# A change to a kernel

A Trainium2 kernel in raw Bass. Each change is traced through the code before it is run; then its result is given, and at the end why.

## The inputs

From the reference program:

~~~python
D_MODEL = 1024
BATCH = 1
SEQ = 512
DEPTH = 2
RW_HEADS = 8
RW_HEAD_DIM = 64
RW_WIDTH = RW_HEADS * RW_HEAD_DIM
RW_DECAY_RANK = 64
RW_ICLR_RANK = 64
RW_GATE_RANK = 128
RW_COLS = 3 * RW_WIDTH + RW_DECAY_RANK + RW_ICLR_RANK + RW_GATE_RANK
RW_GN_EPS = 64e-5
RET_HEADS = 4
RET_QK_DIM = 64
RET_V_DIM = 128
RET_QK_WIDTH = RET_HEADS * RET_QK_DIM
RET_V_WIDTH = RET_HEADS * RET_V_DIM
RET_COLS = 2 * RET_QK_WIDTH + 2 * RET_V_WIDTH
RET_CHUNK = 128
ROPE_BASE = 10000.0
SG_GROUPS = 4
SG_CHUNK = 128
SG_WIDTH = 512
SG_GROUP_DIM = SG_WIDTH // SG_GROUPS
SG_COLS = 2 * SG_WIDTH
N_BRANCH = 3
BRANCH_WIDTH = 512
GATE_COLS = N_BRANCH * D_MODEL
IN_COLS = RW_COLS + RET_COLS + SG_COLS + GATE_COLS
D_FF = 2816
CONV_WIDTH = 3
EPS = 1e-6
N_HEADS = 4
HEAD_DIM = 64
BR_WIDTH = N_HEADS * HEAD_DIM
N_BRANCH_2 = 5
N_MEM = 256
ROPE_THETA = 10000.0
Q_BLOCK = 128
DSA_TOPK_MAX = 256
IDX_HEADS = 4
IDX_DIM = 32
KV_LATENT = 128
NSA_KV_DIM = 64
CMP_LEN = 32
CMP_STRIDE = 16
def setup_inputs(seed=0):
    out = dict(first_inputs(seed))
    for name, value in second_inputs(seed + 1).items():
        if name != "x":
            out[name + "_2"] = value
    return out
def setup_inputs(seed=0):
    import zlib
    import numpy as np
    out = dict(_drawn_inputs(seed))
    spreads = {}
    factors = {'rw_w_up': 8.0,
     'rw_a0': 4.8,
     'rw_k_k': 4.971,
     'rw_k_a': 4.233,
     'rw_lnx_g': 4.426,
     'rw_lnx_b': 8.0,
     'sg_ln_g': 5.07,
     'sg_ln_b': 8.0,
     'ffn_conv_b': 3.88,
     'norm_g_2': 3.821,
     'kv_norm_2': 8.0,
     'nsa_pe_k_2': 8.0,
     'nsa_pe_v_2': 3.962,
     'nsa_wc1_k_2': 2.726,
     'nsa_wc2_k_2': 2.73,
     'mem_norm_2': 8.0,
     'final_norm_2': 2.788}
    for name, (base, spread) in spreads.items():
        noise = np.random.default_rng([zlib.crc32(name.encode()), seed]).standard_normal(out[name].shape)
        drawn = base * np.exp(spread * noise) if base else spread * noise
        out[name] = jnp.asarray(drawn.astype(out[name].dtype))
    for name, factor in factors.items():
        out[name] = (out[name] * factor).astype(out[name].dtype)
    return out
~~~

## The kernel

This version passes the check below. Parts that the changes do not touch are left out, as marked.

~~~python
from contextlib import ExitStack, contextmanager
import numpy as np
import concourse.bass as bass
import concourse.mybir as mybir
F32 = mybir.dt.float32
F32R = mybir.dt.float32r
I32 = mybir.dt.int32
ALU = mybir.AluOpType
ACT = mybir.ActivationFunctionType
AX = mybir.AxisListType
P = 128
T = 512
D = 1024
KD = D // P
DEPTH = 2
CH = 128
NCH = T // CH
# ... lines 18 to 27 left out
    at, out = 0, {}
# ... lines 29 to 69 left out
    half = width // 2
# ... lines 71 to 79 left out
class Own:
    def __init__(self, engine, sem):
        self.engine, self.sem, self.n = engine, sem, 0
    def __call__(self, instruction):
        instruction.then_inc(self.sem, 1)
        self.n += 1
    def settle(self):
        self.engine.wait_ge(self.sem, self.n)
    def tell(self, sem):
        self.settle()
        self.engine.sem_inc(sem, 1)
@contextmanager
def phase(nc, *names):
    with ExitStack() as stack:
        sems = {name: stack.enter_context(nc.semaphore(name)) for name in names}
        with nc.Block() as block:
            yield block, sems
        for sem in sems.values():
            nc.sync.sem_clear(sem)
        nc.all_engine_barrier()
# ... lines 100 to 102 left out
def stream(sp, sems, core, unit, count, blocks=KD, ring=RING, freed="split"):
# ... lines 104 to 130 left out
        mm = block_passes(pe, bank, core, half, k, core.hh[:, k, :], core.hl[:, k, :], k == 0, k == KD - 1)
# ... lines 132 to 172 left out
def low_parts(dve, sems, core, count, first=0):
# ... lines 174 to 191 left out
    low_parts(dve, sems, core, count, first=max(rounds, 1) * RING)
NORM = ["squared", "sum_steps", "rooted", "raw", "h_rounded", "normed"]
def norm_root(act, sems, core, x, tmp, eps, tiles=KD, width=D):
    for k in range(tiles):
        if k >= 4:
            act.wait_ge(sems["sum_steps"], k - 3)
        act.activation(tmp[:, k % 4, :], x[:, k, :], ACT.Square).then_inc(sems["squared"], 1)
    act.wait_ge(sems["sum_steps"], tiles)
    n = x.shape[2]
    act.activation(core.root[:, 0:n], core.banks[7][:, 0:n], ACT.Sqrt, bias=eps, scale=1.0 / width).then_inc(sems["rooted"], 1)
def norm_sum(pe, sems, core, tmp, tiles=KD):
    for k in range(tiles):
        pe.wait_ge(sems["squared"], k + 1)
        n = tmp.shape[2]
        pe.matmul(core.banks[7][:, 0:n], core.ones[:, :], tmp[:, k % 4, :], start=(k == 0), stop=(k == tiles - 1))\
            .then_inc(sems["sum_steps"], 1)
def norm_scale(dve, sems, own, x, root, gain, out, tiles=KD):
    dve.wait_ge(sems["rooted"], 1)
    own(dve.reciprocal(root, root))
    own.settle()
    for k in range(tiles):
        dve.scalar_tensor_tensor(out=out[:, k, :], in0=x[:, k, :], scalar=gain[:, k:k + 1], in1=root,
                                 op0=ALU.mult, op1=ALU.mult).then_inc(sems["normed"], 1)
# ... lines 215 to 219 left out
    dve.wait_ge(sems["rooted"], 1)
# ... lines 221 to 225 left out
            .then_inc(sems["normed"], 1)
    for k in range(KD):
        if k >= 4:
            dve.wait_ge(sems["normed"], k - 3)
# ... lines 230 to 235 left out
def wide(ap, tiles):
    return ap.rearrange("p (a b) -> p a b", a=tiles)
def project_h(nc, core, units, count, out, gain=None, tmp=None, params=()):
    with phase(nc, *LANDED, "projected", "evacuated", "rounded", "split", *NORM, "params", "own") as (block, sems):
        @block.sync
        def _(sp):
            stream(sp, sems, core, units, count)
        @block.scalar
        def _(act):
            for dst, src in params:
                act.dma_start(dst, src).then_inc(sems["params"], 16)
            first_high_parts(act, sems, core)
            if gain is not None:
                norm_root(act, sems, core, core.x, tmp, core.eps[:, 0:1])
                norm_round(act, sems, core, tmp)
            round_and_evacuate(act, sems, core, out, count)
            if params:
                act.wait_ge(sems["params"], 16 * len(params))
        @block.tensor
        def _(pe):
            if gain is not None:
                norm_sum(pe, sems, core, tmp)
                pe.wait_ge(sems["normed"], KD)
            project(pe, sems, core, count)
        @block.vector
        def _(dve):
            if gain is not None:
                low_parts(dve, sems, core, 2, first=0)
                dve.wait_ge(sems["params"], 16 * len(params))
                norm_split(dve, sems, Own(dve, sems["own"]), core, gain, tmp)
                for n in range(2, RING):
                    dve.wait_ge(sems["rounded"], n + 1)
                    low_part(dve, sems, core, (n, KD * P), n % 2)
                low_parts_from(dve, sems, core, count)
            else:
                low_parts(dve, sems, core, count)
def rwkv_prepare(nc, core, b):
    par, small, con, banks = core.par, core.small, core.con, core.banks
# ... lines 274 to 284 left out
            own = Own(dve, sems["own"])
# ... lines 286 to 354 left out
            own = Own(act, sems["own_act"])
# ... lines 356 to 358 left out
            own.tell(sems["hidden"])
# ... lines 360 to 389 left out
            pe.wait_ge(sems["hidden"], 1)
# ... lines 391 to 404 left out
def rwkv_scan(nc, core, b, y):
    con, banks, ident = core.con, core.banks, core.ident
# ... lines 407 to 411 left out
        at = CONST1["level"] + l * P
        return con[:, at:at + P].rearrange("p (o t) -> p o t", o=1).to_broadcast([P, 4, P])
    def token_major(h, m):
        return slice(m * P + h * 64, m * P + h * 64 + 64)
    with phase(nc, "tok_mm", "tok_out", "pair_mm", "pair_out", "level_ready", "x_mm", "x_out", "inv_mm", "inv_out",
               "mix_mm", "mix_out", "u_mm", "u_out", "y_mm", "y_out", "state_mm", "scaled", "own",
               "own_act") as (block, sems):
        @block.vector
        def _(dve):
            own = Own(dve, sems["own"])
# ... lines 422 to 461 left out
        def _(pool):
            for c in range(NCH):
                for l in range(1, 7):
                    for h in range(2):
                        n = (c * 6 + l - 1) * 2 + h
                        w = b["work"][h]
                        if l == 1:
                            pool.wait_ge(sems["pair_out"], (2 * c + h) * 5 + 1)
                        if n >= 2:
                            pool.wait_ge(sems["x_mm"], n - 1)
                        pool.tensor_tensor(w["levelT"][:, :, :], w["negNT"][:, :, :], level(l), ALU.mult)\
                            .then_inc(sems["level_ready"], 1)
        @block.scalar
        def _(act):
            own = Own(act, sems["own_act"])
# ... lines 477 to 493 left out
        def _(pe):
            for c in range(NCH):
# ... lines 496 to 502 left out
                for h in range(2):
                    n = 2 * c + h
                    def pairs(index, left, right):
# ... lines 506 to 512 left out
                        for m in range(4):
                            lo = 64 * h
# ... lines 515 to 548 left out
                for h in range(2):
                    w, lo = b["work"][h], 64 * h
# ... lines 551 to 562 left out
                for h in range(2):
                    pe.wait_ge(sems["u_out"], 2 * c + h + 1)
                    w, lo = b["work"][h], 64 * h
# ... lines 566 to 577 left out
def rwkv_finish(nc, core, b, y):
    par, con, banks = core.par, core.con, core.banks
    centred, squares, root = b["E"], b["B"], b["G"]
# ... lines 581 to 583 left out
        def _(pe):
            for m in range(4):
                pe.matmul(banks[m][:, :], head, y[:, m, :], start=True, stop=True).then_inc(sems["mean_mm"], 1)
            for m in range(4):
                pe.wait_ge(sems["centred"], m + 1)
                pe.matmul(banks[4 + m][:, :], head, squares[:, m, :], start=True, stop=True).then_inc(sems["var_mm"], 1)
        @block.scalar
        def _(act):
            for m in range(4):
                act.wait_ge(sems["var_mm"], m + 1)
                act.activation(root[:, m, :], banks[4 + m][:, :], ACT.Sqrt, bias=core.eps[:, 1:2], scale=1.0 / 64)\
                    .then_inc(sems["rooted"], 1)
        @block.vector
        def _(dve):
            own = Own(dve, sems["own"])
# ... lines 599 to 604 left out
            dve.wait_ge(sems["rooted"], 4)
# ... lines 606 to 615 left out
            own(dve.tensor_tensor(y[:, :, :], centred[:, :, :], b["D"][:, :, :], ALU.mult))
            own.settle()
def retention(nc, core, b, y):
    con, banks, ident = core.con, core.banks, core.ident
# ... lines 620 to 624 left out
    with phase(nc, "rot_mm", "rotated", "k_mm", "k_out", "v_mm", "v_out", "score_mm", "score_out", "kv_mm", "state_ready",
               "y_mm", "y_out", "squared", "summed", "rooted", "gated", "own", "own_act") as (block, sems):
        @block.tensor
        def _(pe):
            rot = table("rot", P)
            for i in range(4):
                src = q if i < 2 else k
                pe.matmul(banks[i][:, :], rot, src[:, i % 2, :], start=True, stop=True).then_inc(sems["rot_mm"], 1)
# ... lines 633 to 655 left out
            for c in range(NCH):
# ... lines 657 to 661 left out
                if c < NCH - 1:
                    for h in range(4):
                        m, lo = h // 2, 64 * (h % 2)
# ... lines 665 to 672 left out
                for half in range(2):
                    for m in range(2):
                        h, lo = 2 * m + half, 64 * half
# ... lines 676 to 684 left out
                pe.wait_ge(sems["squared"], h + 1)
# ... lines 686 to 701 left out
                    .then_inc(sems["rooted"], 1)
        @block.vector
        def _(dve):
            own = Own(dve, sems["own"])
            scale = 64 ** -0.5
# ... lines 707 to 709 left out
                dve.wait_ge(sems["rot_mm"], i + 1)
# ... lines 711 to 739 left out
            dve.wait_ge(sems["rooted"], 4)
            own(dve.reciprocal(b["root"][:, :, :], b["root"][:, :, :]))
            own.settle()
            own(dve.tensor_tensor(y[:, :, :], y[:, :, :], b["root"][:, :, :], ALU.mult))
# ... lines 744 to 747 left out
def spatial_gate(nc, core, b, y):
    con, par, small, banks, ident = core.con, core.par, core.small, core.banks, core.ident
    u, v = b["p_rs"][:, 12:16, :], b["p_rs"][:, 16:20, :]
    squares, root, ws, vt = b["tmp"], b["root"], b["ws"], b["vt"]
    with phase(nc, "activated", "mean_mm", "squared", "var_mm", "rooted", "normed", "t_mm", "t_out", "masked", "mix_mm",
               "own", "own_act") as (block, sems):
        @block.scalar
        def _(act):
            act.activation(v, v, ACT.Gelu).then_inc(sems["activated"], 1)
            act.activation(u, u, ACT.Gelu).then_inc(sems["activated"], 1)
            act.wait_ge(sems["var_mm"], 1)
            act.activation(root[:, 0, :], banks[1][:, :], ACT.Sqrt, bias=core.eps[:, 0:1], scale=1.0 / 512)\
                .then_inc(sems["rooted"], 1)
            for c in range(NCH):
                act.wait_ge(sems["t_mm"], c + 1)
                act.copy(vt[:, c, :], banks[2 + c % 2][:, :]).then_inc(sems["t_out"], 1)
        @block.vector
        def _(dve):
            own = Own(dve, sems["own"])
# ... lines 767 to 775 left out
            for m in range(4):
                dve.tensor_tensor(squares[:, m, :], v[:, m, :], v[:, m, :], ALU.mult).then_inc(sems["squared"], 1)
            dve.wait_ge(sems["rooted"], 1)
# ... lines 779 to 788 left out
            own.tell(sems["normed"])
# ... lines 790 to 795 left out
        def _(pe):
# ... lines 797 to 800 left out
            for m in range(4):
                pe.wait_ge(sems["squared"], m + 1)
                mm = pe.matmul(banks[1][:, :], core.ones[:, :], squares[:, m, :], start=(m == 0), stop=(m == 3))
            mm.then_inc(sems["var_mm"], 1)
            pe.wait_ge(sems["normed"], 1)
# ... lines 806 to 813 left out
            for g in range(4):
                at = SMALL1["sg_b"] + g * P
                bias = small[0:1, at:at + P].rearrange("p (o i) -> p o i", o=1).to_broadcast([1, NCH, P])
# ... lines 817 to 821 left out
def merge(nc, core, layer, units, ys, highs, lows, blocks, merged, gate, part):
    n_br = len(ys)
    banks = core.banks
    width = (KD + blocks) * P
    pair = 2 * n_br
    with phase(nc, *LANDED, "landed4", "projected", "rounded", "split", "gated", "taken", "added", "y_rounded",
# ... lines 828 to 830 left out
        def _(sp):
            def load(n, s):
                sp.dma_start(slot(core, s, width), units[layer * (KD * n_br) + n]).then_inc(sems[names[s]], 16)
            for s in range(n_br):
                load(s, s)
            with sp.Fori(1, KD) as d:
                for s in range(n_br):
                    sp.wait_ge(sems["split"], (d - 1) * n_br + (s + 1))
                    load(d * n_br + s, s)
# ... lines 840 to 886 left out
        def _(dve):
# ... lines 888 to 890 left out
            def unit(u, base, d, added, ahead=True):
# ... lines 892 to 900 left out
                if s:
                    dve.wait_ge(sems["taken"], base + (u + 1))
                    dve.tensor_tensor(merged[:, d, :], merged[:, d, :], part[:, u % 2, :], ALU.add).then_inc(sems["added"], 1)
# ... lines 904 to 918 left out
def add_projection(nc, core, layer, units, src, high, low, blocks, parts):
    x, banks = core.x, core.banks
    count = KD * parts
    with phase(nc, *LANDED, "projected", "rounded", "split", "src_rounded", "src_split", "added") as (block, sems):
        @block.sync
        def _(sp):
            stream(sp, sems, core, lambda n: units[layer * count + n], count, blocks)
        @block.tensor
        def _(pe):
            for n in range(count):
                d, half = n // parts, n % parts
                pe.wait_ge(sems["split"], n + 1)
                if d >= 4:
                    pe.wait_ge(sems["added"], d - 3)
                for k in range(blocks):
                    t = half * blocks + k
                    if d == 0 and src is not None:
                        pe.wait_ge(sems["src_split"], t + 1)
                    mm = block_passes(pe, banks[d % 4][:, :], core, n % 2, k, high[:, t, :], low[:, t, :], t == 0,
                                      t == parts * blocks - 1)
                mm.then_inc(sems["projected"], 1)
        @block.scalar
        def _(act):
            for n in range(count):
                act.wait_ge(sems[LANDED[n % RING]], 16 * (n // RING + 1))
                if n >= 2:
                    act.wait_ge(sems["projected"], n - 1)
                high_part(act, sems, core, (n % RING, blocks * P), n % 2)
                if n < parts and src is not None:
                    for k in range(n * blocks, (n + 1) * blocks):
                        source_high(act, src[:, k, :], high[:, k, :], sems["src_rounded"])
# ... lines 950 to 964 left out
def ffn_up(nc, core, layer, units, conv, high, low, tmp):
    par, banks = core.par, core.banks
    count = 2 * FFN_TILES
    with phase(nc, *LANDED, "projected", "evacuated", "rounded", "split", *NORM, "tapped", "silu", "own",
               "product", "f_rounded", "f_split") as (block, sems):
        @block.sync
        def _(sp):
            stream(sp, sems, core, lambda n: units[layer * count + n], count)
        @block.tensor
        def _(pe):
            norm_sum(pe, sems, core, tmp)
            pe.wait_ge(sems["normed"], KD)
            project(pe, sems, core, count)
# ... lines 978 to 981 left out
        def _(act):
            first_high_parts(act, sems, core)
            norm_root(act, sems, core, core.x, tmp, core.eps[:, 0:1])
# ... lines 985 to 1008 left out
        def _(dve):
            own = Own(dve, sems["own"])
# ... lines 1011 to 1015 left out
            norm_split(dve, sems, own, core, par[:, PAR1["norm2"]:PAR1["norm2"] + 8], tmp)
# ... lines 1017 to 1040 left out
def final_norm(nc, core, gain, out):
    core.count += 1
    with nc.sbuf_tensor(f"final_tmp{core.count}", [P, 4, T], F32) as tmp, phase(nc, *NORM, "own") as (block, sems):
        @block.tensor
        def _(pe):
            norm_sum(pe, sems, core, tmp)
        @block.scalar
        def _(act):
            norm_root(act, sems, core, core.x, tmp, core.eps[:, 0:1])
        @block.vector
        def _(dve):
            norm_scale(dve, sems, Own(dve, sems["own"]), core.x, core.root[:, :], gain, out)
            dve.wait_ge(sems["normed"], KD)
@contextmanager
def split_weights(nc, core, blocks=KD):
    core.count = core.count + 1
# ... lines 1057 to 1059 left out
def block1_layer(nc, core, layer, w):
    with ExitStack() as outer:
        def buf(stack, name, shape, dt=F32):
            return stack.enter_context(nc.sbuf_tensor(name, [P] + shape, dt))
        core.small, core.con = buf(outer, "small1_sb", [NSMALL1]), buf(outer, "con1_sb", [NCONST1])
        core.ident = core.con[:, CONST1["ident"]:CONST1["ident"] + P]
        core.hh, core.hl = buf(outer, "h_high1", [KD, T], F32R), buf(outer, "h_low1", [KD, T], F32R)
        y_rw = buf(outer, "y_rw", [4, T])
        with ExitStack() as stack:
            b = {"p_rw": buf(stack, "p_rw", [RW_TILES, T + 1])}
            with split_weights(nc, core), nc.sbuf_tensor("norm_tmp1", [P, 4, T], F32) as tmp:
# ... lines 1071 to 1112 left out
        merged, gate, part = y_rs, y_rw[:, 0:2, :], y_rw[:, 2:4, :]
# ... lines 1114 to 1128 left out
    L, _, n = w.shape
# ... lines 1130 to 1159 left out
TILES2 = {name: i for i, name in enumerate((
# ... lines 1161 to 1169 left out
N_MEM = 256
CMP_LEN, CMP_STRIDE = 32, 16
# ... lines 1172 to 1176 left out
PAR2, NPAR2 = offsets([("norm", 8), ("kv_norm", 1), ("fox_b", 4), ("mem_norm", 8)])
# ... lines 1178 to 1186 left out
    at = np.arange(896)[None, :] - 384
# ... lines 1188 to 1206 left out
def rope_tables(nc, core, con, tables, positions):
    turn = 2 * np.pi
# ... lines 1209 to 1211 left out
    with phase(nc, "loaded", "reduced", "own") as (block, sems), \
# ... lines 1213 to 1215 left out
        def _(sp):
            sp.dma_start(whole[:, :], positions.to_broadcast([P, T])).then_inc(sems["loaded"], 16)
        @block.vector
        def _(dve):
            own = Own(dve, sems["own"])
# ... lines 1221 to 1227 left out
            for n in range(4):
# ... lines 1229 to 1236 left out
                for part in (high, middle, low):
                    own(dve.scalar_tensor_tensor(out=a, in0=turns[:, :], scalar=-part, in1=a, op0=ALU.mult, op1=ALU.add))
                    own.settle()
                if quarter:
                    own(dve.tensor_scalar(a, a, float(np.pi / 2), None, ALU.add))
                    own.settle()
                for test, by in ((ALU.is_gt, -1.0), (ALU.is_lt, 1.0)):
                    own(dve.tensor_scalar(turns[:, :], a, -by * float(np.pi), by * turn, test, ALU.mult))
                    own.settle()
                    own(dve.tensor_tensor(a, a, turns[:, :], ALU.add))
                    own.settle()
                own(dve.tensor_scalar(a, a, 3.1415925, -3.1415925, ALU.min, ALU.max))
                own.settle()
            own.tell(sems["reduced"])
        @block.scalar
# ... lines 1252 to 1307 stand in the diff
    def table(name, n):
        return con[:, CONST2[name]:CONST2[name] + n]
    rot64, rot32 = table("rot64", P), table("rot32", P)
    ckv, ka = p[:, tl["ckv"], :], b["dsa_k"]
    turning = [(p[:, tl[n], :], rot64, 0, P) for n in ("dsa_q", "dsa_q1", "nsa_q", "nsa_q1", "ks", "kw")]
    turning += [(p[:, tl[n], :], rot32, 2, P) for n in ("idx_q", "idx_k")]
    turning += [(p[:, tl["kc_vc"], :], rot64, 0, 64)]
# ... lines 1315 to 1334 stand in the diff
                        pe.matmul(banks[3 + m][:, :], small[:, at:at + P], ckv, start=True, stop=True)\
# ... lines 1336 to 1358 stand in the diff
                    .then_inc(sems["hid_turned"], 1)
            pe.wait_ge(sems["hid_out"], 2)
            pe.matmul(banks[4][:, 0:N_CMP], small[:, SMALL2["w2_k"]:SMALL2["w2_k"] + P], b["hidden"][:, 0, 0:N_CMP],
                      start=True, stop=True)
# ... lines 1363 to 1368 stand in the diff
            mm.then_inc(sems["cum_mm"], 1)
# ... lines 1370 to 1386 stand in the diff
            own(act.activation(fa[:, :, :], fa[:, :, :], ACT.Exp, scale=-1.0))
            own.settle()
            own(act.activation(fa[:, :, :], fa[:, :, :], ACT.Ln, bias=core.ones[:, 0:1]))
            own.tell(sems["f_exped"])
            own(act.activation(b["tm_s"][:, :, NSA_G:NSA_G + 12], b["tm_s"][:, :, NSA_G:NSA_G + 12], ACT.Sigmoid))
# ... lines 1392 to 1397 stand in the diff
                    .then_inc(sems["hid_silu"], 1)
            act.wait_ge(sems["cmp_mm"], 1)
            own(act.copy(b["cmp_k"][:, :], banks[4][:, 0:N_CMP]))
            own(act.copy(b["cmp_v"][:, :], banks[4][0:N_CMP, 64:128]))
            own.settle()
# ... lines 1403 to 1408 stand in the diff
            dve.wait_ge(sems["ckv_rooted"], 1)
            own(dve.reciprocal(core.root[:, :], core.root[:, :]))
            own.settle()
            own(dve.scalar_tensor_tensor(out=ckv, in0=ckv, scalar=par[:, PAR2["kv_norm"]:PAR2["kv_norm"] + 1],
# ... lines 1413 to 1418 stand in the diff
                s = b["turn"][:, n % 2, :]
                own(dve.tensor_tensor(s[0:rows, :], banks[n % 2][0:rows, :], tables[0:rows, at + 1, :], ALU.mult))
                own(dve.tensor_tensor(x[0:rows, :], x[0:rows, :], tables[0:rows, at, :], ALU.mult))
                own.settle()
                own(dve.tensor_tensor(x[0:rows, :], x[0:rows, :], s[0:rows, :], ALU.add))
                own.tell(sems["turned"])
            x = p[:, tl["kc_vc"], :]
            windows = bass.AP(tensor=x.tensor, offset=x.offset, ap=[list(x.ap[0]), [1, CMP_LEN], [CMP_STRIDE, N_CMP]])
            pos = small[:, SMALL2["pe"]:SMALL2["pe"] + CMP_LEN].rearrange("p (j o) -> p j o", o=1)
            own(dve.tensor_tensor(placed[:, 0:CMP_LEN * N_CMP].rearrange("p (j n) -> p j n", j=CMP_LEN), windows,
                                  pos.to_broadcast([P, CMP_LEN, N_CMP]), ALU.add))
            own.tell(sems["placed"])
# ... lines 1431 to 1433 left out
            own.tell(sems["f_logged"])
            for half in range(2):
                dve.wait_ge(sems["hid_turned"], half + 1)
                dve.tensor_copy(b["hidden"][:, half, 0:N_CMP], banks[5 + half][:, 0:N_CMP]).then_inc(sems["hid_out"], 1)
# ... lines 1438 to 1441 left out
def index_scores(nc, core, b, p):
    con, banks, rel, score = b["con"], core.banks, b["rel"], b["bias"]
    qi, ki = p[:, TILES2["idx_q"], :], p[:, TILES2["idx_k"], :]
    def causal(i):
        at = CONST2["causal"] + 384 - i * P
        return con[:, at:at + (i + 1) * P]
    with phase(nc, "rel_mm", "rel_out", "weighted", "own") as (block, sems):
        @block.tensor
        def _(pe):
            for i in range(1, 4):
                for h in range(4):
                    n = 4 * (i - 1) + h
                    if i > 1:
                        pe.wait_ge(sems["rel_out"], n - 3)
                    pe.matmul(banks[h][:, 0:(i + 1) * P], qi[32 * h:32 * h + 32, i * P:(i + 1) * P],
                              ki[32 * h:32 * h + 32, 0:(i + 1) * P], start=True, stop=True).then_inc(sems["rel_mm"], 1)
        @block.scalar
        def _(act):
            for i in range(1, 4):
                for h in range(4):
                    n = 4 * (i - 1) + h
                    act.wait_ge(sems["rel_mm"], n + 1)
                    if i > 1:
                        act.wait_ge(sems["weighted"], n - 3)
                    act.activation(rel[:, h, 0:(i + 1) * P], banks[h][:, 0:(i + 1) * P], ACT.Relu).then_inc(sems["rel_out"], 1)
        @block.vector
        def _(dve):
            own = Own(dve, sems["own"])
# ... lines 1470 to 1486 left out
def attention(nc, core, b, parts):
    banks, ident = core.banks, core.ident2
# ... lines 1489 to 1491 left out
    for n, part in enumerate(parts):
# ... lines 1493 to 1501 left out
    with phase(nc, "logit_mm", "masked", "exped", "ready", "t_mm0", "t_mm1", "t_out0", "t_out1", "pv_mm", "y_out", "own",
               "ranked", "replaced", "inverted", "scaled") as (block, sems):
        @block.tensor
        def _(pe):
            def logits(n, i):
                if not has(n):
                    return
                part = parts[n]
# ... lines 1510 to 1531 left out
            def values(n):
                if not has(n):
                    return
                part = parts[n]
# ... lines 1536 to 1538 left out
                lo = part["lo"]
# ... lines 1540 to 1558 left out
        def _(act):
# ... lines 1560 to 1565 left out
            def evacuate(n, j):
                if has_block(n, j):
                    rows, first = parts[n]["blocks"][j]
                    act.wait_ge(sems["t_mm0"], count[n, j][1])
                    act.copy(turned[0:rows, n % 2, j, first * P:], banks[4][0:rows, first * P:]).then_inc(sems["t_out0"], 1)
# ... lines 1571 to 1584 left out
        def _(dve):
            own = Own(dve, sems["own"])
            def mask(n, i):
                if not has(n):
                    return
                part = parts[n]
# ... lines 1591 to 1600 left out
            def normalise(n):
                if not has(n):
                    return
                part = parts[n]
# ... lines 1605 to 1612 left out
                own.tell(sems["inverted"])
# ... lines 1614 to 1616 left out
                own.tell(sems["ready"])
# ... lines 1618 to 1622 left out
            def output(n):
                if has(n) and parts[n]["last"]:
                    part = parts[n]
                    dve.wait_ge(sems["pv_mm"], n + 1)
                    lo, done = part["lo"], sum(m < n for m in outs)
                    dve.tensor_tensor(part["out"], banks[6 + done % 2][lo:lo + 64, :], part["z"], ALU.mult).then_inc(sems["y_out"], 1)
# ... lines 1629 to 1660 left out
def stick_breaking(nc, core, b, p):
    con, banks = b["con"], core.banks
    tl = TILES2
    width = [T - j * P for j in range(4)]
    at = [sum(width[:j]) for j in range(5)]
# ... lines 1666 to 1670 left out
    with phase(nc, "z_mm", "z_out", "logged", "soft", "cum_mm", "less", "weights", "pv_mm", "y_out", "own", "own_act") as (block, sems):
        @block.tensor
        def _(pe):
            def logits(h):
                m, lo = h // 2, 64 * (h % 2)
# ... lines 1676 to 1682 left out
            for h in range(4):
                m, lo = h // 2, 64 * (h % 2)
# ... lines 1685 to 1705 left out
        def _(act):
            own = Own(act, sems["own_act"])
            def whole(buf, h):
                return buf[:, h % 2, 0:at[4]]
            def logarithm(h):
                if h >= 2:
                    act.wait_ge(sems["pv_mm"], h - 1)
                for j in range(4):
# ... lines 1714 to 1716 left out
                    own.tell(sems["z_out"])
                own(act.activation(whole(soft, h), whole(soft, h), ACT.Exp, scale=-1.0))
                own.settle()
                act.activation(whole(soft, h), whole(soft, h), ACT.Ln, bias=core.ones[:, 0:1]).then_inc(sems["logged"], 1)
# ... lines 1721 to 1727 left out
        def _(dve):
            own = Own(dve, sems["own"])
            def softplus(h):
# ... lines 1731 to 1738 left out
                own.tell(sems["soft"])
# ... lines 1740 to 1744 left out
            for h in range(4):
# ... lines 1746 to 1750 left out
                own.tell(sems["less"])
# ... lines 1752 to 1754 left out
                m, lo = h // 2, 64 * (h % 2)
# ... lines 1756 to 1768 left out
def block2_layer(nc, core, layer, w, con, tables):
    with ExitStack() as outer:
        def buf(stack, name, shape, dt=F32, rows=P):
            return stack.enter_context(nc.sbuf_tensor(name, [rows] + shape, dt))
        tl = TILES2
        queries = buf(outer, "queries", [Q_TILES, T])
        core.hh, core.hl = buf(outer, "h_high3", [KD, T], F32R), buf(outer, "h_low3", [KD, T], F32R)
        inner = outer.enter_context(ExitStack())
        others = buf(inner, "others", [IN2_TILES - Q_TILES, T])
        p = TwoBuffers(queries, others)
        with split_weights(nc, core), nc.sbuf_tensor("norm_tmp3", [P, 4, T], F32) as tmp:
            project_h(nc, core, lambda n: w["in2"][layer * IN2_TILES + n], IN2_TILES,
                      ((Q_TILES, lambda n: queries[:, n, :]), (IN2_TILES, lambda n: others[:, n - Q_TILES, :])),
# ... lines 1782 to 1801 stand in the diff
                b["z"] = core.ring[:, 0:2560].rearrange("p (h n) -> p h n", h=2)
                b["soft"] = core.ring[:, 2560:5120].rearrange("p (h n) -> p h n", h=2)
                stick_breaking(nc, core, b, p)
                b["bias"] = core.ring[:, 8 * T:12 * T].rearrange("p (i s) -> p i s", i=4)
                b["top"] = buf(scratch, "top", [4, 8])
                with ExitStack() as temporary:
                    b["rel"] = buf(temporary, "rel", [4, T])
                    index_scores(nc, core, b, p)
                b["probs"] = [buf(scratch, f"probs{n}", [4, T]) for n in range(2)] + [p[:, tl["sb_k"]:tl["sb_k"] + 4, :]]
                b["probsT"] = core.ring[:, 0:8 * T].rearrange("p (a j t) -> p a j t", a=2, j=4)
                def causal(i):
                    at = CONST2["causal"] + 384 - i * P
                    return con[:, at:at + (i + 1) * P]
# ... lines 1815 to 1817 left out
                def part(name, h, k, values, mask, keys=grow, blocks=triangle, extra=None, row=None, first=True, last=True):
                    m, lo = h // 2, 64 * (h % 2)
# ... lines 1820 to 1855 left out
        merged, gate, part = queries[:, 0:KD, :], queries[:, KD:KD + 2, :], queries[:, KD + 2:KD + 4, :]
# ... lines 1857 to 1863 left out
def layout2(i):
    w = i["w_in_2"]
    at, c = 0, {}
# ... lines 1867 to 1881 left out
    wm = i["w_mem_kv_2"]
    a["wm2"] = np.concatenate([by_tiles(wm[:, :, 0:256], KD).reshape(DEPTH, 2, P, KD * P).transpose(0, 2, 1, 3)
                               .reshape(DEPTH, P, -1), rows(wm[:, :, 256:], KD)], 2)
# ... lines 1885 to 1892 left out
    w1 = [i[n].reshape(DEPTH, CMP_LEN, 64, P).transpose(0, 2, 1, 3) for n in ("nsa_wc1_k_2", "nsa_wc1_v_2")]
# ... lines 1894 to 1896 left out
def program(nc, w, positions, out, blocks=(1, 2)):
    core = Core()
    with ExitStack() as stack:
        def buf(ctx, name, shape):
            return ctx.enter_context(nc.sbuf_tensor(name, [P] + shape, F32))
        core.x, core.ring = buf(stack, "x", [KD, T]), buf(stack, "ring", [RING_COLUMNS])
        core.count = 0
        core.root, core.ones, core.eps, core.tiny = (buf(stack, "root", [T]), buf(stack, "ones", [P]), buf(stack, "eps", [2]),
                                                     buf(stack, "tiny", [64]))
        core.banks = [stack.enter_context(nc.psum_tensor(f"bank{n}", [P, T], F32)) for n in range(8)]
        gains = buf(stack, "gains", [2 * KD])
        with ExitStack() as ctx:
            core.par = buf(ctx, "par1_sb", [NPAR1])
            with phase(nc, "loaded") as (block, sems):
                @block.sync
                def _(sp):
                    for dst, src in ((core.x[:, :, :], w["x"]), (gains[:, :], w["gains"])):
                        sp.dma_start(dst, src).then_inc(sems["loaded"], 16)
                    sp.wait_ge(sems["loaded"], 32)
                @block.vector
                def _(dve):
                    dve.memset(core.ones[:, :], 1.0)
                    dve.memset(core.eps[:, 0:1], EPS)
                    dve.memset(core.eps[:, 1:2], GN_EPS)
# ... lines 1921 to 1924 left out
        if 2 in blocks:
            with ExitStack() as ctx:
# ... lines 1927 to 1929 left out
                with phase(nc, "loaded") as (block, sems):
                    @block.sync
                    def _(sp):
                        sp.dma_start(con[:, :], w["con2"]).then_inc(sems["loaded"], 16)
                        sp.wait_ge(sems["loaded"], 16)
                    @block.vector
                    def _(dve):
                        dve.memset(core.zeros[:, :], 0.0)
# ... lines 1938 to 1941 left out
        with phase(nc, "stored") as (block, sems):
            @block.sync
            def _(sp):
                sp.dma_start(out, core.x[:, :, :]).then_inc(sems["stored"], 16)
                sp.wait_ge(sems["stored"], 16)
# ... lines 1947 to 1963 left out
~~~

## The check

Each version is built for the chip and then run in the instruction-level simulator with its race detector on. The run must end, and the outputs must be finite and agree with the reference within bounds. A version can fail by a data race, a semaphore race, a deadlock, NaN or inf, wrong values, a read of memory that it has not written, or a refusal by the build. The simulator fills memory that was never written with NaN and refuses most reads of bytes that still belong to an earlier tile.

## Change 1, to the kernel above

~~~diff
--- before.py
+++ after.py
@@ -1252,56 +1252,6 @@
         def _(act):
             act.wait_ge(sems["reduced"], 1)
             act.activation(tables[:, :, :], angle[:, :, :], ACT.Sin)
-def token_major(nc, core, layer, w, b, p):
-    banks, par, tl = core.banks, core.par, TILES2
-    mem, memh, wm = b["mem"], b["memh"], core.ring
-    with phase(nc, "mem_landed", "turn_mm", "mk_mm", "mv_mm", "sums", *NORM, "own", "own_act") as (block, sems):
-        @block.sync
-        def _(sp):
-            sp.dma_start(mem[:, :, :], w["mem"]).then_inc(sems["mem_landed"], 16)
-            sp.dma_start(wm[:, 0:4 * KD * P], w["wm2"][layer]).then_inc(sems["mem_landed"], 16)
-        @block.tensor
-        def _(pe):
-            for i in range(4):
-                for m in range(4):
-                    mm = pe.transpose(banks[i][:, m * P:(m + 1) * P], p[:, tl["fox_v"] + m, i * P:(i + 1) * P], core.ident2)
-                pe.transpose(banks[4][:, i * P:(i + 1) * P], p[:, tl["vs_vw"], i * P:(i + 1) * P], core.ident2)
-                mm = pe.transpose(banks[5][:, i * P:(i + 1) * P], p[:, tl["scalars"], i * P:(i + 1) * P], core.ident2)
-            mm.then_inc(sems["turn_mm"], 1)
-            norm_sum(pe, sems, core, b["mem_tmp"])
-            pe.wait_ge(sems["normed"], KD)
-            pe.wait_ge(sems["mem_landed"], 32)
-            for m in range(2):
-                for k in range(KD):
-                    mm = pe.matmul(banks[6][:, m * 256:(m + 1) * 256], wm[:, (m * KD + k) * P:(m * KD + k + 1) * P],
-                                   memh[:, k, :], start=(k == 0), stop=(k == KD - 1))
-            mm.then_inc(sems["mk_mm"], 1)
-            pe.wait_ge(sems["rooted"], 1)
-            for m in range(2):
-                for k in range(KD):
-                    at = 2 * KD * P + k * 256
-                    mm = pe.matmul(banks[7][:, m * 256:(m + 1) * 256], memh[:, k, m * P:(m + 1) * P], wm[:, at:at + 256],
-                                   start=(k == 0), stop=(k == KD - 1))
-            mm.then_inc(sems["mv_mm"], 1)
-        @block.scalar
-        def _(act):
-            own = Own(act, sems["own_act"])
-            act.wait_ge(sems["mem_landed"], 32)
-            norm_root(act, sems, core, mem, b["mem_tmp"], core.eps[:, 0:1])
-            act.wait_ge(sems["turn_mm"], 1)
-            for i in range(4):
-                own(act.copy(p[:, tl["fox_v"] + i, :], banks[i][:, :]))
-            for n, name in enumerate(("vs_vw", "scalars")):
-                own(act.copy(p[:, tl[name], :], banks[4 + n][:, :]))
-            act.wait_ge(sems["mk_mm"], 1)
-            own(act.copy(b["mem_k"][:, :, :], wide(banks[6][:, :], 2)))
-            act.wait_ge(sems["mv_mm"], 1)
-            own(act.copy(b["mem_v"][:, :, :], wide(banks[7][:, :], 2)))
-            own.settle()
-        @block.vector
-        def _(dve):
-            norm_scale(dve, sems, Own(dve, sems["own"]), mem, core.root[:, 0:N_MEM],
-                       par[:, PAR2["mem_norm"]:PAR2["mem_norm"] + 8], memh)
 def prepare2(nc, core, b, p):
     con, small, par, banks, tables = b["con"], core.small, core.par, core.banks, b["tables"]
     tl = TILES2
@@ -1315,20 +1265,59 @@
     turning += [(ka[:, m, :], rot64, 0, P) for m in range(2)]
     n_turn = len(turning)
     f, fa, lf = b["tm_s"][:, :, FOX_F:FOX_F + 4], b["f_abs"], b["f_log"]
-    w1 = core.ring
+    wm = w1 = core.ring
+    half_w = 2 * KD * P
+    mem, mem_tmp = b["mem"], wide(core.ring[:, 2 * half_w:2 * half_w + 4 * N_MEM], 4)
+    squares = core.ring[:, 2 * half_w + 4 * N_MEM:2 * half_w + 4 * N_MEM + T]
+    mem_root = core.ring[:, 2 * half_w + 4 * N_MEM + T:2 * half_w + 5 * N_MEM + T]
     placed = b["turn"][:, :, :].rearrange("p a t -> p (a t)")
-    with phase(nc, "w1_landed", "ckv_squared", "ckv_sum", "ckv_rooted", "ckv_normed", "ka_mm", "ka_out", "va_mm", "va_out",
+    with phase(nc, "mem_landed", "wm_landed0", "wm_landed1", "turn_mm", "turn_out", "squared", "sum_steps", "rooted", "normed", "mk_mm",
+               "mk_out", "mv_mm", "mv_out", "w1_landed0", "w1_landed1", "ckv_squared", "ckv_sum", "ckv_rooted", "ckv_normed", "ka_mm", "ka_out", "va_mm", "va_out",
                "rot_mm", "turned", "placed", "hid_mm", "hid_silu", "hid_turned", "hid_out", "cmp_mm", "f_biased", "f_exped", "f_logged", "cum_mm",
                "own", "own_act") as (block, sems):
         @block.sync
         def _(sp):
-            sp.dma_start(w1[:, 0:CMP_LEN * P], b["w1_dram"]).then_inc(sems["w1_landed"], 16)
+            sp.dma_start(mem[:, :, :], b["mem_dram"]).then_inc(sems["mem_landed"], 16)
+            for m in range(2):
+                part = slice(m * half_w, (m + 1) * half_w)
+                sp.dma_start(wm[:, part], b["wm_dram"][:, part]).then_inc(sems[f"wm_landed{m}"], 16)
+            for m, used in enumerate(("mk_mm", "mv_mm")):
+                part = slice(m * half_w, (m + 1) * half_w)
+                sp.wait_ge(sems[used], 1)
+                sp.dma_start(w1[:, part], b["w1_dram"][:, part]).then_inc(sems[f"w1_landed{m}"], 16)
         @block.tensor
         def _(pe):
+            for i in range(4):
+                mm = pe.transpose(banks[1][:, i * P:(i + 1) * P], p[:, tl["scalars"], i * P:(i + 1) * P], core.ident2)
+            mm.then_inc(sems["turn_mm"], 1)
             pe.wait_ge(sems["ckv_squared"], 1)
-            pe.matmul(banks[2][:, :], core.ones[:, :], b["squares"][:, :], start=True, stop=True).then_inc(sems["ckv_sum"], 1)
+            pe.matmul(banks[7][:, :], core.ones[:, :], squares, start=True, stop=True).then_inc(sems["ckv_sum"], 1)
+            pe.matmul(banks[0][:, :], turning[0][1], turning[0][0], start=True, stop=True).then_inc(sems["rot_mm"], 1)
+            for i in range(4):
+                for m in range(4):
+                    pe.transpose(banks[2 + i][:, m * P:(m + 1) * P], p[:, tl["fox_v"] + m, i * P:(i + 1) * P], core.ident2)
+                mm = pe.transpose(banks[6][:, i * P:(i + 1) * P], p[:, tl["vs_vw"], i * P:(i + 1) * P], core.ident2)
+            mm.then_inc(sems["turn_mm"], 1)
+            pe.wait_ge(sems["turn_out"], 1)
+            def memory_keys(m):
+                for k in range(KD):
+                    mm = pe.matmul(banks[6][:, m * 256:(m + 1) * 256], wm[:, (m * KD + k) * P:(m * KD + k + 1) * P],
+                                   mem[:, k, :], start=(k == 0), stop=(k == KD - 1))
+                return mm
             for n, (x, rot, _, _) in enumerate(turning):
+                if n == 3:
+                    pe.wait_ge(sems["ckv_rooted"], 1)
+                    for k in range(KD):
+                        pe.wait_ge(sems["squared"], k + 1)
+                        pe.matmul(banks[7][:, 0:N_MEM], core.ones[:, :], mem_tmp[:, k % 4, :], start=(k == 0),
+                                  stop=(k == KD - 1)).then_inc(sems["sum_steps"], 1)
+                if n == 8:
+                    pe.wait_ge(sems["normed"], KD)
+                    pe.wait_ge(sems["wm_landed0"], 16)
+                    pe.wait_ge(sems["turn_out"], 2)
+                    memory_keys(0)
                 if n == n_turn - 2:
+                    memory_keys(1).then_inc(sems["mk_mm"], 1)
                     pe.wait_ge(sems["ckv_normed"], 1)
                     for m in range(2):
                         at = SMALL2["w_uk"] + m * P
@@ -1336,23 +1325,34 @@
                             .then_inc(sems["ka_mm"], 1)
                     for i in range(4):
                         at = SMALL2["w_uv"]
-                        mm = pe.matmul(banks[5 + i // 2][:, (i % 2) * 256:(i % 2) * 256 + 256], ckv[:, i * P:(i + 1) * P],
+                        mm = pe.matmul(banks[(2, 5)[i // 2]][:, (i % 2) * 256:(i % 2) * 256 + 256], ckv[:, i * P:(i + 1) * P],
                                        small[:, at:at + 256], start=True, stop=True)
                     mm.then_inc(sems["va_mm"], 1)
                     pe.wait_ge(sems["ka_out"], 2)
                 if n >= 2:
                     pe.wait_ge(sems["turned"], n - 1)
-                pe.matmul(banks[n % 2][:, :], rot, x, start=True, stop=True).then_inc(sems["rot_mm"], 1)
-            pe.wait_ge(sems["w1_landed"], 16)
+                if n:
+                    pe.matmul(banks[n % 2][:, :], rot, x, start=True, stop=True).then_inc(sems["rot_mm"], 1)
+            pe.wait_ge(sems["wm_landed1"], 16)
+            pe.wait_ge(sems["rooted"], 1)
+            for m in range(2):
+                for k in range(KD):
+                    at = half_w + k * 256
+                    mm = pe.matmul(banks[7][:, m * 256:(m + 1) * 256], mem[:, k, m * P:(m + 1) * P], wm[:, at:at + 256],
+                                   start=(k == 0), stop=(k == KD - 1))
+            mm.then_inc(sems["mv_mm"], 1)
             pe.wait_ge(sems["placed"], 1)
-            pe.wait_ge(sems["ckv_rooted"], 1)
-            for half in range(2):
-                lo = 64 * half
-                for j in range(CMP_LEN):
+            pe.wait_ge(sems["va_out"], 1)
+            for j in range(CMP_LEN):
+                if j % (CMP_LEN // 2) == 0:
+                    pe.wait_ge(sems[f"w1_landed{j // (CMP_LEN // 2)}"], 16)
+                for half in range(2):
+                    lo = 64 * half
                     mm = pe.matmul(banks[2 + half][0:N_CMP, 0:P], placed[lo:lo + 64, j * N_CMP:(j + 1) * N_CMP],
                                    w1[lo:lo + 64, j * P:(j + 1) * P], start=(j == 0), stop=(j == CMP_LEN - 1))
-                mm.then_inc(sems["hid_mm"], 1)
-            pe.wait_ge(sems["va_out"], 1)
+                    if j == CMP_LEN - 1:
+                        mm.then_inc(sems["hid_mm"], 1)
+            pe.wait_ge(sems["mk_out"], 1)
             for half in range(2):
                 pe.wait_ge(sems["hid_silu"], half + 1)
                 pe.transpose(banks[5 + half][:, 0:N_CMP], b["hidden_t"][0:N_CMP, half, :], core.ident2[0:N_CMP, 0:N_CMP])\
@@ -1363,6 +1363,7 @@
             pe.matmul(banks[4][0:N_CMP, 64:128], b["hidden"][:, 1, 0:N_CMP], small[:, SMALL2["w2_v"]:SMALL2["w2_v"] + 64],
                       start=True, stop=True).then_inc(sems["cmp_mm"], 1)
             pe.wait_ge(sems["f_logged"], 1)
+            pe.wait_ge(sems["mv_out"], 1)
             for j in range(4):
                 at = CONST2["after"] + 384 - j * P
                 mm = pe.matmul(banks[7][0:4, :], lf[:, j, :], con[:, at:at + T], start=(j == 0), stop=(j == 3))
@@ -1370,17 +1371,25 @@
         @block.scalar
         def _(act):
             own = Own(act, sems["own_act"])
-            act.activation(b["squares"][:, :], ckv, ACT.Square).then_inc(sems["ckv_squared"], 1)
+            act.activation(squares, ckv, ACT.Square).then_inc(sems["ckv_squared"], 1)
+            act.wait_ge(sems["turn_mm"], 1)
+            act.copy(p[:, tl["scalars"], :], banks[1][:, :]).then_inc(sems["turn_out"], 1)
             act.wait_ge(sems["ckv_sum"], 1)
-            act.activation(core.root[:, :], banks[2][:, :], ACT.Sqrt, bias=core.eps[:, 0:1], scale=1.0 / P)\
+            act.activation(core.root[:, :], banks[7][:, :], ACT.Sqrt, bias=core.eps[:, 0:1], scale=1.0 / P)\
                 .then_inc(sems["ckv_rooted"], 1)
-            for m in range(2):
-                act.wait_ge(sems["ka_mm"], m + 1)
-                act.copy(ka[:, m, :], banks[3 + m][:, :]).then_inc(sems["ka_out"], 1)
-            act.wait_ge(sems["va_mm"], 1)
-            for i in range(2):
-                own(act.copy(b["dsa_v"][:, 2 * i:2 * i + 2, :], wide(banks[5 + i][:, :], 2)))
-            own.tell(sems["va_out"])
+            act.wait_ge(sems["turn_mm"], 2)
+            for i in range(4):
+                own(act.copy(p[:, tl["fox_v"] + i, :], banks[2 + i][:, :]))
+            own(act.copy(p[:, tl["vs_vw"], :], banks[6][:, :]))
+            own.tell(sems["turn_out"])
+            act.wait_ge(sems["mem_landed"], 16)
+            for k in range(KD):
+                if k >= 4:
+                    act.wait_ge(sems["sum_steps"], k - 3)
+                act.activation(mem_tmp[:, k % 4, :], mem[:, k, :], ACT.Square).then_inc(sems["squared"], 1)
+            act.wait_ge(sems["sum_steps"], KD)
+            act.activation(mem_root, banks[7][:, 0:N_MEM], ACT.Sqrt, bias=core.eps[:, 0:1], scale=1.0 / D)\
+                .then_inc(sems["rooted"], 1)
             act.wait_ge(sems["f_biased"], 1)
             own(act.activation(fa[:, :, :], lf[:, :, :], ACT.Abs))
             own.settle()
@@ -1392,6 +1401,17 @@
             for name in ("dsa_z", "fox_z", "sb_z", "nsa_z", "mem_z"):
                 z = p[:, tl[name]:tl[name] + 2, :]
                 own(act.activation(z, z, ACT.Silu))
+            act.wait_ge(sems["mk_mm"], 1)
+            act.copy(b["mem_k"][:, :, :], wide(banks[6][:, :], 2)).then_inc(sems["mk_out"], 1)
+            for m in range(2):
+                act.wait_ge(sems["ka_mm"], m + 1)
+                act.copy(ka[:, m, :], banks[3 + m][:, :]).then_inc(sems["ka_out"], 1)
+            act.wait_ge(sems["va_mm"], 1)
+            for i in range(2):
+                own(act.copy(b["dsa_v"][:, 2 * i:2 * i + 2, :], wide(banks[(2, 5)[i]][:, :], 2)))
+            own.tell(sems["va_out"])
+            act.wait_ge(sems["mv_mm"], 1)
+            act.copy(b["mem_v"][:, :, :], wide(banks[7][:, :], 2)).then_inc(sems["mv_out"], 1)
             for half in range(2):
                 act.wait_ge(sems["hid_mm"], half + 1)
                 act.activation(b["hidden_t"][0:N_CMP, half, :], banks[2 + half][0:N_CMP, 0:P], ACT.Silu)\
@@ -1403,6 +1423,7 @@
         @block.vector
         def _(dve):
             own = Own(dve, sems["own"])
+            dve.wait_ge(sems["turn_out"], 1)
             fb = par[:, PAR2["fox_b"]:PAR2["fox_b"] + 4].rearrange("p (o h) -> p o h", o=1).to_broadcast([P, 4, 4])
             own(dve.tensor_tensor(lf[:, :, :], f, fb, ALU.add))
             own.tell(sems["f_biased"])
@@ -1413,6 +1434,8 @@
                                          in1=core.root[:, :], op0=ALU.mult, op1=ALU.mult))
             own.tell(sems["ckv_normed"])
             for n, (x, _, at, rows) in enumerate(turning):
+                if n == 4:
+                    norm_scale(dve, sems, own, mem, mem_root, par[:, PAR2["mem_norm"]:PAR2["mem_norm"] + 8], mem)
                 if n == n_turn - 2:
                     dve.wait_ge(sems["ka_out"], 2)
                 dve.wait_ge(sems["rot_mm"], n + 1)
@@ -1782,20 +1805,17 @@
                       core.par[:, PAR2["norm"]:PAR2["norm"] + 8], tmp,
                       ((core.par[:, 0:NPAR2], w["par2"][layer]), (core.small[:, 0:NSMALL2], w["small2"][layer])))
         with ExitStack() as stack:
-            b = {"con": con, "tables": tables, "w1_dram": w["w1_2"][layer]}
+            b = {"con": con, "tables": tables, "w1_dram": w["w1_2"][layer],
+                 "wm_dram": w["wm2"][layer], "mem_dram": w["mem"]}
             b["tm_v"] = p[:, tl["fox_v"]:tl["fox_v"] + 4, :]
             b["tm_kv"], b["tm_s"] = (wide(p[:, tl[n], :], 4) for n in ("vs_vw", "scalars"))
             b["mem_k"], b["mem_v"] = buf(stack, "mem_k", [2, N_MEM]), buf(stack, "mem_v", [2, 256])
-            with ExitStack() as scratch:
-                b["mem"], b["memh"] = buf(scratch, "mem_x", [KD, N_MEM]), buf(scratch, "mem_h", [KD, N_MEM])
-                b["mem_tmp"] = buf(scratch, "mem_tmp", [4, N_MEM])
-                token_major(nc, core, layer, w, b, p)
             b["dsa_k"], b["dsa_v"] = buf(stack, "dsa_k", [2, T]), buf(stack, "dsa_v", [4, 256])
             b["cmp_k"], b["cmp_v"] = buf(stack, "cmp_k", [N_CMP]), buf(stack, "cmp_v", [64], rows=N_CMP)
             b["f_abs"], b["f_log"], b["cum"] = buf(stack, "f_abs", [4, 4]), buf(stack, "f_log", [4, 4]), buf(stack, "cum", [2, T], rows=4)
             b["stats"] = buf(stack, "stats", [2, 12])
             with ExitStack() as scratch:
-                b["turn"], b["squares"], b["hidden"] = buf(scratch, "turn", [2, T]), buf(scratch, "ckv2", [T]), buf(scratch, "hidden", [2, 32])
+                b["turn"], b["mem"], b["hidden"] = buf(scratch, "turn", [2, T]), buf(scratch, "mem_x", [KD, N_MEM]), buf(scratch, "hidden", [2, 32])
                 b["hidden_t"] = buf(scratch, "hidden_t", [2, P])
                 prepare2(nc, core, b, p)
             with ExitStack() as scratch:
~~~

### Trace

1. The diff, hunk by hunk.
- `token_major` goes, with its phase and its buffers `mem_h` and `mem_tmp`.
- `prepare2` setup: `wm = w1 = core.ring`, `half_w = 2*8*128 = 2048`, and new ring views `mem_tmp`, `squares`, `mem_root`. The phase gets about 15 more semaphore names.
- SP: one load of `mem`, two of `wm`, then `w1` in two halves behind `mk_mm` and `mv_mm`.
- PE: transposes to banks 1 to 6, ckv sum to bank 7, rotation 0 hoisted, memory sums at n=3, keys at n=8 and 9 in bank 6, va in banks 2 and 5, values in bank 7, hidden loop interleaved, waits `mk_out` and `mv_out`.
- ACT: new copies, squares and roots; the ka/va copies move after the Silu group.
- DVE: a wait on `turn_out`, and `norm_scale` in place on `mem` at n=4.
- `block2_layer`: `wm_dram`, `mem_dram`, and `mem_x` in place of `ckv2`.

2. Ring ranges. `wm` and `w1` take 0..4095; `mem_tmp` 4096..5119 (4 x 256); `squares` 5120..5631; `mem_root` 5632..5887, which is 256 columns. Later code slices `core.ring[:, 8 * T:12 * T]`, up to 6144, so the views fit and are disjoint. `project_h` used the ring in an earlier phase, and `phase` closes with a barrier.

3. Is `w1` loaded over weights still in use? Keys read columns (m*8+k)*128, 0..2047, exactly half 0. `mk_mm` sits on the last matmul of `memory_keys(1)`. Values read 2048 + k*256 up to 4095, half 1, and `mv_mm` sits on their last. SP waits for each before its DMA. MATMULs complete in program order, as the Trainium skill's TensorE page states, so one increment covers both key groups. Each DMA has its own semaphore, and the consumer waits for 16. The hidden loop waits `w1_landed0` at j=0 and `w1_landed1` at j=16; column 16*128 = 2048 is where half 1 begins.

4. Bank 1. The scalar transposes raise `turn_mm` to 1; ACT copies and raises `turn_out` to 1; PE has `wait_ge(sems["turn_out"], 1)` before rotation n=1 writes bank 1. Bank 0: rotation 0 raises `rot_mm` to 1, DVE raises `turned` to 1, and n=2 waits for 1. Only `if n:` skips the repeated matmul, so `rot_mm` still totals 11 (6+2+1+2).

5. Can the second increment of `turn_out` overtake the first? The first is attached to the scalar copy; the second is a `sem_inc` after settling `own_act` at 5, counting four fox copies and one vs copy that follow on ACT. ACT is strict FIFO, so the fifth own copy finishes after the scalar copy. The value 1 can only mean the scalar copy.

6. Banks 2 to 6. The second `turn_mm` covers all fox and vs transposes; ACT copies, then `turn_out` reaches 2. PE waits for 2 at n=8 before keys enter bank 6. Banks 3, 4 (ka) and 2, 5 (va) are written at n=9, also behind it. The copies overwrite `p` tiles only after every transpose has read them. The hoisted rotation reads `dsa_q`, which no transpose touches.

7. Bank 6 holds two groups of 256 columns. Group m=0 ends at n=8; m=1 starts at n=9, and its `start` clears bits, not data. The sums of m=0 stay, since nothing accumulates there again. ACT reads after `mk_mm`; the hidden transpose into bank 6 follows `mk_out`, and the one into bank 5 follows `va_out`.

8. Bank 7. The ckv sum is read by ACT, which gives `ckv_rooted`; PE waits for that at n=3. Memory sums are read by the Sqrt, giving `rooted`; PE waits for it before values. Values are read, giving `mv_out`; PE waits for it before the cumulative sums. All three reuses are closed.

9. Memory norm counts. ACT squares k=0..3 freely, and k=4 waits `sum_steps` 1, k=7 waits 4: four slots. PE waits `squared` k+1. The Sqrt waits `sum_steps` 8. DVE at n=4 waits `rooted`, which follows all squares, so the in-place scale cannot disturb them, and the DMA landing reaches DVE through ACT's `mem_landed` wait. The reciprocal is settled before its readers. PE waits `normed` 8 before keys; values come later and use the same normalised `mem`, as `memh` was used.

10. Does any cycle arise? PE n=3 needs `squared`, which ACT gives after `turn_mm` 2, already issued, and `ckv_sum`. DVE n=4 needs `rooted`, which needs only PE's n=3 sums. ACT then waits `f_biased`, raised by DVE before its loop. PE n=8 needs `normed` and `turned` 7, reachable after DVE n=4. At n=9 PE raises `mk_mm` before `ka_mm`, the order ACT waits in; DVE waits `ka_out` 2, and PE likewise after issuing va. ACT stands at `mv_mm` while PE finishes n=9, 10; those need DVE alone. `placed`, then the two w1 halves, then `hid_mm` follow. No cycle appears.

11. Removed block: its barrier once ordered the turned scalars before use. DVE now waits `turn_out` 1 before reading `f`. The Sigmoid on `tm_s` is on ACT, the writer, and comes after `wait_ge(sems["f_biased"], 1)`, which follows DVE's wait on that copy: same-engine visibility is covered. `tm_v` and `tm_kv` show no reader among the printed `prepare2` lines, and are settled before `turn_out` 2.

12. ckv. ACT's Square raises `ckv_squared`, PE sums, and DVE rewrites ckv only after `ckv_rooted`. ka and va wait `ckv_normed`. DVE uses `core.root` here and `mem_root` there, so the second norm does not overwrite the first. `squares` is written by ACT before PE reads it.

13. Hidden loop. Halves use rows 0..63 and 64..127, different row tiles, now alternating. The PSUM page forbids different row tiles in one bank at once; here half 0 goes to bank 2 and half 1 to bank 3. Each group's start is at j=0 in its own bank. At j=31 half 0 increments, then half 1, matching `hid_mm` waits 1 and 2. Bank 2 is free through `va_out`, bank 3 through `ka_out`, bank 4 for `cmp_mm` likewise.

14. Space. `stack` buffers besides `mem_k`/`mem_v`: 4096+4096+124+256+64+64+4096+96 = 12892 bytes. The prepare scratch is 4096+8192+256+1024 = 13568, together 26460. The later scratch holds `top` 128 and two `probs` of 8192 on the same 12892, 29404 at least, and that already fitted. Operands are legal: DMAs touch SBUF and DRAM only, each vector op has SBUF inputs at partition 0, and PSUM copies are fp32.

15. DRAM slices. `wm2` is concatenated as three dimensions, so `[layer]` is two-dimensional with 4096 columns, of which `[:, part]` takes 2048. The assembly of `w1_2` is in left-out lines; the old copy into a 2-D slice of 4096 columns fits a 2-D source.

16. End of phase. `mk_out`, `mv_out`, both `w1_landed`, `normed`, `squared`, `sum_steps` and `turn_out` each have a wait for their final value, so the clears find nothing in flight.

17. Weighing: no fault was found. The riskiest access is the `w1` DMA over live memory weights, closed by `sp.wait_ge(sems[used], 1)`; next is bank 7 with four users, closed by `ckv_rooted`, `rooted` and `mv_out`. The version is expected to pass.

Verdict before the run: it passes the check (chance of passing: 90 in 100).

### Result

The version passed the check.

## Why change 1 passed

A near version failed with a semaphore race:

~~~text
SemaphoreRace: PE (I-8154) waits for semaphore $120 wm_landed >= 16, which can be met by SP (I-8082) (incremented it to 16) and also by SP (I-8087) (incremented it to 32): on hardware the wait may pass after either.
~~~

From that version to this one:

~~~diff
--- before.py
+++ after.py
@@ -1272,6 +1272,6 @@
     mem_root = core.ring[:, 2 * half_w + 4 * N_MEM + T:2 * half_w + 5 * N_MEM + T]
     placed = b["turn"][:, :, :].rearrange("p a t -> p (a t)")
-    with phase(nc, "mem_landed", "wm_landed", "turn_mm", "turn_out", "squared", "sum_steps", "rooted", "normed", "mk_mm",
-               "mk_out", "mv_mm", "mv_out", "w1_landed", "ckv_squared", "ckv_sum", "ckv_rooted", "ckv_normed", "ka_mm", "ka_out", "va_mm", "va_out",
+    with phase(nc, "mem_landed", "wm_landed0", "wm_landed1", "turn_mm", "turn_out", "squared", "sum_steps", "rooted", "normed", "mk_mm",
+               "mk_out", "mv_mm", "mv_out", "w1_landed0", "w1_landed1", "ckv_squared", "ckv_sum", "ckv_rooted", "ckv_normed", "ka_mm", "ka_out", "va_mm", "va_out",
                "rot_mm", "turned", "placed", "hid_mm", "hid_silu", "hid_turned", "hid_out", "cmp_mm", "f_biased", "f_exped", "f_logged", "cum_mm",
                "own", "own_act") as (block, sems):
@@ -1281,9 +1281,9 @@
             for m in range(2):
                 part = slice(m * half_w, (m + 1) * half_w)
-                sp.dma_start(wm[:, part], b["wm_dram"][:, part]).then_inc(sems["wm_landed"], 16)
+                sp.dma_start(wm[:, part], b["wm_dram"][:, part]).then_inc(sems[f"wm_landed{m}"], 16)
             for m, used in enumerate(("mk_mm", "mv_mm")):
                 part = slice(m * half_w, (m + 1) * half_w)
                 sp.wait_ge(sems[used], 1)
-                sp.dma_start(w1[:, part], b["w1_dram"][:, part]).then_inc(sems["w1_landed"], 16)
+                sp.dma_start(w1[:, part], b["w1_dram"][:, part]).then_inc(sems[f"w1_landed{m}"], 16)
         @block.tensor
         def _(pe):
@@ -1314,5 +1314,5 @@
                 if n == 8:
                     pe.wait_ge(sems["normed"], KD)
-                    pe.wait_ge(sems["wm_landed"], 16)
+                    pe.wait_ge(sems["wm_landed0"], 16)
                     pe.wait_ge(sems["turn_out"], 2)
                     memory_keys(0)
@@ -1334,5 +1334,5 @@
                 if n:
                     pe.matmul(banks[n % 2][:, :], rot, x, start=True, stop=True).then_inc(sems["rot_mm"], 1)
-            pe.wait_ge(sems["wm_landed"], 32)
+            pe.wait_ge(sems["wm_landed1"], 16)
             pe.wait_ge(sems["rooted"], 1)
             for m in range(2):
@@ -1346,5 +1346,5 @@
             for j in range(CMP_LEN):
                 if j % (CMP_LEN // 2) == 0:
-                    pe.wait_ge(sems["w1_landed"], 16 * (1 + j // (CMP_LEN // 2)))
+                    pe.wait_ge(sems[f"w1_landed{j // (CMP_LEN // 2)}"], 16)
                 for half in range(2):
                     lo = 64 * half
~~~

The easiest place to break is the load of the memory weights. SP issues both `wm` halves back to back with no wait between them, and PE needs only the first half at n == 8. The near version gave both DMAs `wm_landed`, and PE waited there for 16. The message says that wait "can be met by" I-8082, which took it to 16, and also by I-8087, which took it to 32.

The Trainium skill's DMA page gives the chip's side. A DMA's semaphore counts up to 16 engines that finish independently. With two DMAs in flight on one semaphore, early completions of the second can fill the count while part of the first is still missing.

This version increments `sems[f"wm_landed{m}"]`, so the waits on `wm_landed0` and `wm_landed1` for 16 each have one source.

The `w1` halves got the same split. Their first wait follows `mv_mm` in PE's stream, when SP may already have issued the second load, so a shared `w1_landed` would likely have been open too. The message does not name it.

Overwriting is a separate matter. `sp.wait_ge(sems[used], 1)` keeps each `w1` half behind the last matmul that reads that half of `wm`.

The trace in hindsight. The forecast was right. Step 3 decided it with "Each DMA has its own semaphore, and the consumer waits for 16", though it spelled out the waits only for `w1`. The last step ranked the overwrite of live weights and bank 7 higher, and did not name the shared count that the near version failed on. The recount agrees: 11 rotations, ring views whose last column is 5887, and 12892, 13568 and 29404 bytes. Step 15 rested partly on the left-out assembly of `w1_2`. The pass settles, for the simulator, the doubts over bank 7, the in-place norm of `mem` and a possible cycle among PE, ACT, DVE and SP. It settles nothing about the chip.

To carry over. When one load is split into several DMAs so that a consumer can start on the first part, check that each part has its own semaphore wherever two of them can be in flight at a wait for a partial count. Check separately that each reload waits for the last reader of its own range.
